# Two-layer transformer backbone with attention, gated linear attention and modulated feed-forward

A Trainium2 kernel in raw Bass, and a series of changes to it. Each change is traced through the code, then its result is given.

The kernel runs two layers over 512 tokens, the last blocks over 256 of them; a layer has feed-forward blocks, attention, gated linear attention heads and an output projection, with a modulated norm in front of its sub-blocks. The sync engine loads weight units into the two slots of `raw`; the scalar engine copies each unit to `WH`, the vector engine forms the remainder `WL`, and the tensor engine multiplies the high and low parts into the eight banks of `PS`. The scalar, vector and GpSimd engines do the norms, activations, gates and splits between the matmuls, partly in hardware loops and partly in unrolled code. Buffers of different phases share SBUF through nested allocation stacks. All ordering between engines is by explicit semaphores, such as `wl_ready` and `unit_done` per weight unit and `lg_done` and `o_done` per head.

## The inputs

The reference program's inputs, by name, type and shape:

~~~text
x: float32 [1, 256, 1024]
c: float32 [1, 1024]
ctx: float32 [1, 256, 1024]
c_ctx: float32 [1024]
w_mod: float32 [2, 1024, 9216]
b_mod: float32 [2, 9216]
norm_w: float32 [2, 3, 1024]
ffn1_w13: float32 [2, 1024, 5632]
ffn1_w2: float32 [2, 2816, 1024]
ffn2_w13: float32 [2, 1024, 5632]
ffn2_w2: float32 [2, 2816, 1024]
w_in: float32 [2, 1024, 6688]
q_norm_w: float32 [2, 128]
k_norm_w: float32 [2, 128]
attn_sink: float32 [2, 8]
gla_gate_w_fwd: float32 [2, 16, 512]
gla_gate_b_fwd: float32 [2, 512]
gla_gate_w_bwd: float32 [2, 16, 512]
gla_gate_b_bwd: float32 [2, 512]
gla_norm_w: float32 [2, 256]
w_branch_attn: float32 [2, 1024, 1024]
w_branch_gla: float32 [2, 1024, 1024]
w_out: float32 [2, 1024, 1024]
~~~

## The kernel

This version passes the check below. Parts that the changes do not touch are left out, as marked.

~~~python
from contextlib import ExitStack
import numpy as np
import concourse.bass as bass
import concourse.mybir as mybir
F32 = mybir.dt.float32
F32R = mybir.dt.float32r
U8 = mybir.dt.uint8
ALU = mybir.AluOpType
ACT = mybir.ActivationFunctionType
AX = mybir.AxisListType
P = 128
D = 1024
LN_EXP = "natural_log_exp_and_others"
KT = D // P
S = 256
T2 = 2 * S
NTB = T2 // P
DEPTH = 2
N_MOD = 9
EPS = 1e-6
D_FF = 2816
FT = D_FF // P
GROUPS = FT // 2
HEADS = 8
KVH = 2
GRP = HEADS // KVH
SCALE = P ** -0.5
GH = 4
DV = 256
RANK = 16
TEMP = 16.0
UW = 256
UN = KT * UW
COL = dict(ak=0, av=256, gk=512, gv=1024, lr=2048, aq=2080, gq=3104, gr=3616, ga=4640, gg=5664)
LEVELS = [64, 32, 16, 8, 4, 2, 1]
MOD_UNITS = N_MOD * D // UW
MOD_FIRST = 14
FFN_SEGMENTS = [[(11, 2)], [(11, 2)], [(7, 2), (4, 0)], [(11, 0)]]
def schedule():
    start, n = {}, 0
    def take(name, count):
        nonlocal n
        start[name] = n
        n += count
# ... lines 45 to 59 left out
START = schedule()
N_UNITS = START["end"]
def hybrid_backbone(nc, a, out):
    ctx = ExitStack()
    with ctx:
        def sb(name, shape, dt=F32, stack=ctx):
            return stack.enter_context(nc.sbuf_tensor(name, shape, dt))
        def sem(name):
            return ctx.enter_context(nc.semaphore(name))
        PS = ctx.enter_context(nc.psum_tensor("PS", [P, 8, 512], F32))
# ... lines 70 to 73 left out
        WH = sb("WH", [P, 2, UN], F32R)
        WL = sb("WL", [P, 2, UN], F32R)
# ... lines 76 to 79 left out
        Q_NORM, K_NORM, BIAS_F, BIAS_B, GLA_NORM = 0, 2, 4, 12, 20
# ... lines 81 to 87 left out
        amask = sb("amask", [P, 2, P])
        lmask = sb("lmask", [P, len(LEVELS), P], U8)
        negsink = sb("negsink", [P, DEPTH * HEADS])
        epsc = sb("epsc", [P, 2])
        gw = sb("gw", [32, 2, GH * P])
        coefA = sb("coefA", [P, KT, 2])
        coefG = sb("coefG", [P, KT, 2])
        rstd = sb("rstd", [P, T2])
        small = sb("small", [P, 64])
        with ExitStack() as r:
            sq = sb("sq", [P, KT, T2], stack=r)
        with ExitStack() as r:
            xin = sb("xin", [P, NTB, D], stack=r)
            rows = sb("rows", [P, 4, P], stack=r)
            xout = sb("xout", [P, S // P, D], stack=r)
            lmask_f = sb("lmask_f", [P, len(LEVELS), P], stack=r)
        with ExitStack() as r:
            hidH = sb("hidH", [P, FT, T2], F32R, stack=r)
            hidL = sb("hidL", [P, FT, T2], F32R, stack=r)
            sg = sb("sg", [P, 2, T2], stack=r)
            hf = sb("hf", [P, 2, T2], stack=r)
        with ExitStack() as r:
            actH = sb("actH", [P, KT, T2], F32R, stack=r)
            actL = sb("actL", [P, KT, T2], F32R, stack=r)
            with ExitStack() as r2:
                kH = sb("kH", [P, KVH, T2], F32R, stack=r2)
                kL = sb("kL", [P, KVH, T2], F32R, stack=r2)
                vH = sb("vH", [P, NTB, UW], F32R, stack=r2)
                vL = sb("vL", [P, NTB, UW], F32R, stack=r2)
                prob = sb("prob", [P, GRP, T2], stack=r2)
                ptH = sb("ptH", [P, NTB, GRP * P], F32R, stack=r2)
# ... lines 119 to 123 left out
            with ExitStack() as r2:
# ... lines 125 to 128 left out
                with ExitStack() as r3:
                    lrT = sb("lrT", [32, T2], stack=r3)
                    gkq = sb("gkq", [P, 2, 2, T2], stack=r3)
                    gvn = sb("gvn", [P, NTB, DV], stack=r3)
                    sgr = sb("sgr", [P, 2, T2], stack=r3)
                    b2 = sb("b2", [P, 2, T2], stack=r3)
                    dq = sb("dq", [P, 2, 2, T2], stack=r3)
                    A = sb("A", [P, T2], stack=r3)
                    khn = sb("khn", [P, 2, T2], stack=r3)
                    on = khn
                    st = sb("st", [P, 6, DV], stack=r3)
                    dec = sb("dec", [P, 2, NTB], stack=r3)
        const_in = sem("const_in")
        x_in = sem("x_in")
        rows_in = sem("rows_in")
# ... lines 144 to 182 left out
        qk_parts = sem("qk_parts")
        qk_rot = sem("qk_rot")
        qk_hi = sem("qk_hi")
        qk_ready = sem("qk_ready")
        at_score = sem("at_score")
        at_masked = sem("at_masked")
        at_max = sem("at_max")
        at_negmax = sem("at_negmax")
        ident_in = sem("ident_in")
        lmask_in = sem("lmask_in")
        lmask_ready = sem("lmask_ready")
        at_nm = sem("at_nm")
        at_exp = sem("at_exp")
        at_den = sem("at_den")
        at_rden = sem("at_rden")
        at_prob = sem("at_prob")
        at_t = sem("at_t")
        at_pth = sem("at_pth")
        at_ptl = sem("at_ptl")
        at_out = sem("at_out")
# ... lines 203 to 216 left out
        lg_ln = sem("lg_ln")
        lg_min = sem("lg_min")
        g_ready = sem("g_ready")
        b_ready = sem("b_ready")
# ... lines 221 to 241 left out
        wmod_d = [a["w_mod"][l].rearrange("(k p) c -> p k c", p=P) for l in range(DEPTH)]
        win_d = [a["w_in"][l].rearrange("(k p) c -> p k c", p=P) for l in range(DEPTH)]
        w13_d = [a[w][l].rearrange("(k p) c -> p k c", p=P) for l in range(DEPTH) for w in ("ffn1_w13", "ffn2_w13")]
        w2_d = [a[w][l].rearrange("(k p) c -> p k c", p=P) for l in range(DEPTH) for w in ("ffn1_w2", "ffn2_w2")]
        wba_d = [a["w_branch_attn"][l].rearrange("(k p) c -> p k c", p=P) for l in range(DEPTH)]
        wbg_d = [a["w_branch_gla"][l].rearrange("(k p) c -> p k c", p=P) for l in range(DEPTH)]
        wout_d = [a["w_out"][l].rearrange("(k p) c -> p k c", p=P) for l in range(DEPTH)]
        def tokens(k):
            return T2 if k < 3 else S
        def qtokens(l):
            return T2 if l == 0 else S
        SETS = [[(kv, qb) for kv in range(KVH) for qb in range(qtokens(l) // P)] for l in range(DEPTH)]
        set0 = [0, len(SETS[0])]
        tile0 = 10
        def keys(qb):
            return (0, NTB) if qb < 2 else (S, 2)
        def nbase(name):
            return START[name]
# ... lines 260 to 269 left out
        def _(sp):
# ... lines 271 to 275 left out
            for at, name in ((Q_NORM, "q_norm_w"), (K_NORM, "k_norm_w"), (BIAS_F, "gla_gate_b_fwd"),
                             (BIAS_B, "gla_gate_b_bwd"), (GLA_NORM, "gla_norm_w")):
                src = a[name].rearrange("l (r p) -> (l r) p", p=P)
                sp.dma_start(rows[64 + at:64 + at + src.shape[0], 3, :], src).then_inc(rows_in, 16)
            def load(n, slot, view, shape, pair=0):
                if pair == 0 and not (isinstance(n, int) and n < 2):
                    sp.wait_ge(wl_ready, n - 1)
                if pair == 1:
                    sp.wait_ge(wl_ready, n)
                dst = raw[:, slot, :].rearrange("p (k c) -> p k c", k=shape)
                sp.dma_start(dst, view).then_inc(raw_in[slot], 16)
            s0 = START["mod"]
            load(0, 0, wmod_d[0][:, :, 0:UW], KT)
            load(1, 1, wmod_d[0][:, :, UW:2 * UW], KT)
            sp.dma_start(xin[:, 0:2, :], a["x"][0].rearrange("(t p) d -> p t d", p=P)).then_inc(x_in, 16)
            sp.dma_start(xin[:, 2:4, :], a["ctx"][0].rearrange("(t p) d -> p t d", p=P)).then_inc(x_in, 16)
            for dst, name in ((ones, "c_ones"), (swap, "c_swap"), (ropeC, "c_cos"), (ropeS, "c_sin")):
                sp.dma_start(dst[:], a[name]).then_inc(const_in, 16)
            sp.dma_start(amask[:], a["c_amask"]).then_inc(const_in, 16)
            sp.dma_start(lmask_f[:], a["c_lmask"]).then_inc(lmask_in, 16)
            sp.dma_start(negsink[:], a["attn_sink"].rearrange("l h -> (l h)").partition_broadcast(P)).then_inc(sink_in, 16)
            with sp.Fori(1, MOD_FIRST // 2) as i:
                for s in range(2):
                    load(2 * i + s, s, wmod_d[0][:, :, bass.ds(sp.snap((2 * i + s) * UW), UW)], KT)
            def load_gates(l):
                sp.wait_ge(gw_zero, 1)
                if l:
                    sp.wait_ge(lg_done, GH * l)
                sp.dma_start(gw[0:RANK, 0, :], a["gla_gate_w_fwd"][l]).then_inc(gw_in, 16)
                sp.dma_start(gw[RANK:2 * RANK, 1, :], a["gla_gate_w_bwd"][l]).then_inc(gw_in, 16)
            for k in range(4):
                l = k // 2
                if k % 2 == 1:
                    n = START[("attn_proj", l)]
                    cols = [COL["av"], COL["ak"]] + [COL["aq"] + j * UW for j in range(4)]
                    for j, c in enumerate(cols):
                        load(n + j, (n + j) % 2, win_d[l][:, :, c:c + UW], KT)
                    n = START[("branch_a", l)]
                    with sp.Fori(0, 4) as i:
                        load(n + 2 * i, n % 2, win_d[l][:, :, bass.ds(sp.snap(COL["ga"] + i * UW), UW)], KT, 1)
                        load(n + 2 * i + 1, (n + 1) % 2, wba_d[l][:, :, bass.ds(sp.snap(i * UW), UW)], KT, 2)
                    load_gates(l)
                    n = START[("gla_proj", l)]
                    cols = [COL["lr"]]
                    for pr in range(2):
                        cols += [COL["gk"] + pr * UW, COL["gq"] + pr * UW]
                        for h in (2 * pr, 2 * pr + 1):
                            cols += [COL["gv"] + h * UW, COL["gr"] + h * UW]
                    for j, c in enumerate(cols):
                        load(n + j, (n + j) % 2, win_d[l][:, :, c:c + UW], KT)
                    n = START[("branch_g", l)]
                    with sp.Fori(0, 4) as i:
                        load(n + 2 * i, n % 2, win_d[l][:, :, bass.ds(sp.snap(COL["gg"] + i * UW), UW)], KT, 1)
                        load(n + 2 * i + 1, (n + 1) % 2, wbg_d[l][:, :, bass.ds(sp.snap(i * UW), UW)], KT, 2)
                    n = START[("out", l)]
                    with sp.Fori(0, 2) as i:
                        for s in range(2):
                            load(n + 2 * i + s, (n + s) % 2, wout_d[l][:, :, bass.ds(sp.snap((2 * i + s) * UW), UW)], KT)
                g0 = 0
                for s, (iters, fill) in enumerate(FFN_SEGMENTS[k]):
                    n, per = START[("ffn_in", k, s)], 2 + fill
                    with sp.Fori(0, iters) as i:
                        load(n + per * i, n % 2, w13_d[k][:, :, bass.ds(sp.snap(D_FF + (i + g0) * UW), UW)], KT, 1)
                        load(n + per * i + 1, (n + 1) % 2, w13_d[k][:, :, bass.ds(sp.snap((i + g0) * UW), UW)], KT, 2)
                        for f in range(fill):
                            q0 = MODQ0[(k, s)]
                            lm, c0 = divmod(q0, MOD_UNITS)
                            load(n + per * i + 2 + f, (n + f) % 2,
                                 wmod_d[lm][:, :, bass.ds(sp.snap((c0 + f + fill * i) * UW), UW)], KT)
                    g0 += iters
                n = START[("ffn_out", k)]
                with sp.Fori(0, GROUPS // 2) as i:
                    for s in range(2):
                        load(n + 2 * i + s, (n + s) % 2, w2_d[k][:, bass.ds(sp.snap((2 * i + s) * 2), 2), :], 2)
                load(n + GROUPS - 1, (n + GROUPS - 1) % 2, w2_d[k][:, FT - 2:FT, :], 2)
            sp.wait_ge(out_ready, 2)
            sp.dma_start(out[0].rearrange("(t p) d -> p t d", p=P), xout[:]).then_inc(out_in_dram, 16)
            sp.wait_ge(out_in_dram, 16)
        @block.gpsimd
        def _(pool):
# ... lines 356 to 358 left out
            def norm(n, T):
                pool.wait_ge(rstd_done, n + 1)
                for kt in range(KT):
                    nc.gpsimd.tensor_tensor(sq[:, kt, 0:T], xT[:, kt, 0:T], rstd[:, 0:T], ALU.mult).then_inc(xn_done, 1)
            def diffs(l, q):
                T = qtokens(l)
# ... lines 365 to 370 left out
                ins.then_inc(lv_diff, 1)
                for v, m in enumerate(LEVELS):
                    i = v + 1
                    if i >= 2:
# ... lines 375 to 393 left out
        def _(act):
            def prep(n, par):
                if isinstance(n, int) and n >= N_UNITS:
                    return
                act.wait_ge(raw_in[par], (n // 2 + 1) * 16 if isinstance(n, int) else 8 * (n - par) + 16)
                if not (isinstance(n, int) and n < 2):
                    act.wait_ge(unit_done, n - 1)
                nc.scalar.copy(WH[:, par, :], raw[:, par, :]).then_inc(wh_ready, 1)
            act.wait_ge(vec_t, 3)
            nc.scalar.activation(condT[:], PS[:, 7, 0:16].rearrange("p (c k) -> p c k", c=2), ACT.Silu).then_inc(cond_silu, 1)
            act.wait_ge(cond_silu, 1)
            nc.scalar.copy(cst[:, :, 0:2].rearrange("p k c -> p c k"), condT[:]).then_inc(cst_hi, 1)
            prep(0, 0)
            act.wait_ge(eps_ready, 1)
            with act.Fori(0, MOD_FIRST // 2) as i:
                for s in range(2):
                    prep(2 * i + s + 1, (s + 1) % 2)
            def norm(n, T, width=D):
                nc.scalar.preload_act_table_set(LN_EXP)
                for kt in range(KT):
                    act.wait_ge(x_ready, KT * n + kt + 1)
                    nc.scalar.activation(sq[:, kt, 0:T], xT[:, kt, 0:T], ACT.Square).then_inc(sq_done, 1)
                act.wait_ge(ss_done, n + 1)
                nc.scalar.activation(rstd[:, 0:T], PS[:, 0, 0:T], ACT.Ln, bias=epsc[:, 0:1], scale=1.0 / width).then_inc(ln_done, 1)
                act.wait_ge(ln_done, n + 1)
                nc.scalar.activation(rstd[:, 0:T], rstd[:, 0:T], ACT.Exp, scale=-0.5).then_inc(rstd_done, 1)
                for kt in range(KT):
                    act.wait_ge(hf_done, KT * n + kt + 1)
                    nc.scalar.copy(hH[:, kt, 0:T], sq[:, kt, 0:T]).then_inc(h_hi, 1)
            def ffn(k):
                T, g0 = tokens(k), GROUPS * k
                done = 0
                nc.scalar.preload_act_table(ACT.Silu)
                for s, (iters, fill) in enumerate(FFN_SEGMENTS[k]):
                    n, per = START[("ffn_in", k, s)], 2 + fill
                    gb = g0 + done
                    with act.Fori(0, iters) as i:
                        u = n + per * i
                        prep(u + 1, (n + 1) % 2)
                        act.wait_ge(unit_done, u + 1)
                        act.wait_ge(gated, gb + i)
                        nc.scalar.activation(sg[:, :, 0:T], PS[:, 0:2, 0:T], ACT.Silu).then_inc(silu_done, 1)
                        prep(u + 2, n % 2)
                        act.wait_ge(gated, gb + i + 1)
                        nc.scalar.copy(hidH[:, bass.ds(2 * (i + done), 2), 0:T], hf[:, :, 0:T]).then_inc(hid_hi, 1)
                        for f in range(fill):
                            prep(u + 3 + f, (n + 1 + f) % 2)
                    done += iters
                n = START[("ffn_out", k)]
                with act.Fori(0, GROUPS // 2) as i:
                    for s in range(2):
                        prep(n + 2 * i + s + 1, (n + s + 1) % 2)
                prep(n + GROUPS, (n + GROUPS) % 2)
            def qk_tiles(l, j):
                return [(tile0 * l + 2 * (j - 1) + e, T2 if j == 1 else qtokens(l)) for e in range(2)]
            def attn_proj(l):
                n = START[("attn_proj", l)]
                prep(n + 1, (n + 1) % 2)
                act.wait_ge(unit_done, n + 1)
                nc.scalar.copy(vH[:], PS[:, 0:2, :].rearrange("p a (b c) -> p (a b) c", c=UW)).then_inc(v_hi, 1)
                def squares(j):
                    act.wait_ge(unit_done, n + j + 1)
# ... lines 456 to 468 left out
                def split(j):
                    for e, (t, T) in enumerate(qk_tiles(l, j)):
                        act.wait_ge(qk_rot, t + 1)
                        dst = kH[:, e, 0:T] if j == 1 else actH[:, 2 * (j - 2) + e, 0:T]
                        nc.scalar.copy(dst, qn[:, e, 0:T]).then_inc(qk_hi, 1)
# ... lines 474 to 481 left out
            def attention(l):
# ... lines 483 to 494 left out
                for i, (kv, qb) in enumerate(sets):
                    k0, nkb = keys(qb)
                    act.wait_ge(at_t, A0 + i + 1)
                    nc.scalar.copy(ptH[:, 0:nkb, :], PS[:, 4:4 + nkb, :]).then_inc(at_pth, 1)
                    if i + 1 < len(sets):
                        exps(i + 1)
                    act.wait_ge(at_out, A0 + i + 1)
                    nc.scalar.copy(actH[:, GRP * kv:GRP * (kv + 1), qb * P:(qb + 1) * P],
                                   PS[:, 4, :].rearrange("p (g q) -> p g q", g=GRP)).then_inc(at_yh, 1)
            def branch(l, which):
                T = qtokens(l)
                n = START[(("branch_a", "branch_g")[which], l)]
                c0 = 8 * l + 4 * which
                nc.scalar.preload_act_table(ACT.Sigmoid)
                with act.Fori(0, 4) as i:
                    prep(n + 2 * i + 1, (n + 1) % 2)
                    act.wait_ge(unit_done, n + 2 * i + 1)
                    act.wait_ge(br_done, c0 + i)
                    nc.scalar.activation(gate[:, :, 0:T], PS[:, 0:2, 0:T], ACT.Sigmoid).then_inc(sig_done, 1)
                    prep(n + 2 * i + 2, n % 2)
            def gla_head(l, h, n):
                q, T = GH * l + h, qtokens(l)
                nb, c = T // P, 9 * (GH * l + h)
                nc.scalar.preload_act_table_set(LN_EXP)
                act.wait_ge(lg_done, q + 1)
                if q:
                    act.wait_ge(lv_exp, c)
                for d, at in ((0, BIAS_F), (1, BIAS_B)):
                    act.wait_ge(lg_min, 2 * q + d + 1)
                    nc.scalar.activation(b2[:, d, :], PS[:, 6 + d, :], ACT.Abs, bias=vecT[:, at + GH * l + h:at + GH * l + h + 1]).then_inc(lg_abs, 1)
                act.wait_ge(lg_abs, 2 * q + 2)
                nc.scalar.activation(b2[:], b2[:], ACT.Exp, scale=-1.0).then_inc(lg_exp, 1)
                act.wait_ge(lg_exp, q + 1)
                nc.scalar.activation(b2[:], b2[:], ACT.Ln, bias=epsc[:, 1:2]).then_inc(lg_ln, 1)
                prep(n + 1, (n + 1) % 2)
                act.wait_ge(b_ready, q + 1)
                bv = b2[:].rearrange("p d (n m) -> p d n m", m=P)
                if q:
                    act.wait_ge(st_step, 6 * q)
                nc.scalar.activation(dec[:, 0, :], bv[:, 0, :, P - 1], ACT.Exp, scale=1.0 / TEMP)
                nc.scalar.activation(dec[:, 1, :], bv[:, 1, :, 0], ACT.Exp, scale=1.0 / TEMP)
                act.wait_ge(lv_diff, 8 * q + 1)
                nc.scalar.activation(dq[:, 0, :, :], dq[:, 0, :, :], ACT.Exp, scale=1.0 / TEMP).then_inc(lv_exp, 1)
                act.wait_ge(diag_mm, q + 1)
                if q:
                    act.wait_ge(o_done, q)
                nc.scalar.activation(A[:, 0:T], PS[:, 5, 0:T], ACT.Copy, scale=2.0).then_inc(diag_ready, 1)
                for i in range(1, 8):
                    act.wait_ge(lv_diff, 8 * q + i + 1)
                    nc.scalar.activation(dq[:, i % 2, :, 0:T], dq[:, i % 2, :, 0:T], ACT.Exp, scale=1.0 / TEMP).then_inc(lv_exp, 1)
                    if i == 1:
                        act.wait_ge(lv_mm, 8 * q + 1)
                        nc.scalar.copy(khn[:], PS[:, 6:8, :]).then_inc(kh_ready, 1)
                        act.wait_ge(unit_done, n + 1)
                        nc.scalar.copy(gvn[:], PS[:, 0:2, :].rearrange("p a (b c) -> p (a b) c", c=DV)).then_inc(v_gla, 1)
                    if i == 3:
                        prep(n + 2, n % 2)
                act.wait_ge(lv_mm, 8 * q + 7)
                nc.scalar.activation(dq[:, 0, :, 0:T], b2[:, :, 0:T], ACT.Exp, scale=1.0 / TEMP).then_inc(lv_exp, 1)
                act.wait_ge(unit_done, n + 2)
                if q:
                    act.wait_ge(yg_f, 2 * q)
                nc.scalar.activation(sgr[:, :, 0:T], PS[:, 2:4, 0:T], ACT.Silu).then_inc(r_ready, 1)
                nc.scalar.preload_act_table_set(LN_EXP)
                act.wait_ge(o_done, q + 1)
                for b in range(nb):
                    nc.scalar.activation(khn[:, b // 2, b % 2 * DV:b % 2 * DV + DV], PS[:, 6 + b // 2, b % 2 * DV:b % 2 * DV + DV],
                                         ACT.Square, accum_out=small[:, 32 + b:33 + b]).then_inc(o_sq, 1)
                oq = o_sq_base(l, h) + nb
                act.wait_ge(o_sq, oq)
                nc.scalar.activation(small[:, 36:36 + nb], small[:, 32:32 + nb], ACT.Ln, bias=epsc[:, 0:1], scale=1.0 / DV).then_inc(o_ln, 1)
                act.wait_ge(o_ln, q + 1)
                nc.scalar.activation(small[:, 40:40 + nb], small[:, 36:36 + nb], ACT.Exp, scale=-0.5).then_inc(o_rs, 1)
                for e in range(2):
                    act.wait_ge(yg_f, 2 * q + e + 1)
                    nc.scalar.copy(actH[:, 2 * h + e, 0:T], dq[:, 1, e, 0:T]).then_inc(yg_hi, 1)
            def o_sq_base(l, h):
                return (GH * NTB + 2 * h) if l else NTB * h
            def gla(l):
# ... lines 574 to 578 left out
                for pr in range(2):
                    for z in range(2):
                        T = T2 if z == 0 else qtokens(l)
# ... lines 582 to 592 left out
            def merge_split(l):
                T = qtokens(l)
                act.wait_ge(br_done, 8 * (l + 1))
                for kt in range(KT):
                    nc.scalar.copy(actH[:, kt, 0:T], merged[:, kt, 0:T]).then_inc(m_hi, 1)
            def out_proj(l):
                n = START[("out", l)]
                for j in range(4):
                    prep(n + j + 1, (n + j + 1) % 2)
# ... lines 602 to 615 left out
        def _(dve):
            def prep(n, par):
                if isinstance(n, int) and n >= N_UNITS:
                    return
                dve.wait_ge(wh_ready, n + 1)
                nc.vector.tensor_tensor(WL[:, par, :], raw[:, par, :], WH[:, par, :].bitcast(F32), ALU.subtract).then_inc(wl_ready, 1)
# ... lines 622 to 627 left out
            dve.wait_ge(cst_hi, 1)
            nc.vector.tensor_tensor(cst[:, :, 2:4].rearrange("p k c -> p c k"), condT[:],
                                    cst[:, :, 0:2].rearrange("p k c -> p c k").bitcast(F32), ALU.subtract).then_inc(cst_ready, 1)
            prep(0, 0)
            for kt in range(KT):
                dve.wait_ge(x_t, kt + 1)
                nc.vector.tensor_copy(xT[:, kt, :], PS[:, kt, :]).then_inc(x_ready, 1)
            dve.wait_ge(sink_in, 16)
            nc.vector.tensor_scalar(negsink[:], negsink[:], -1.0, None, ALU.mult)
            dve.wait_ge(lmask_in, 16)
            nc.vector.tensor_copy(lmask[:], lmask_f[:]).then_inc(lmask_ready, 1)
            def mod_post(n, q, par):
                dve.wait_ge(unit_done, n + 1)
                dve.wait_ge(mod_done, q)
                ps = PS[:, 4 + par, 0:8].rearrange("p (m c) -> p m c", m=2)
                tmp = small[:, 48:52].rearrange("p (m c) -> p m c", m=2)
                nc.vector.tensor_tensor(tmp, ps[:, :, 0:2], bmodT[:, bass.ds(2 * q, 2)].unsqueeze(2).to_broadcast([P, 2, 2]), ALU.add).then_inc(mod_part, 1)
                dve.wait_ge(mod_part, q + 1)
                nc.vector.tensor_tensor(mod[:, bass.ds(2 * q, 2), :], tmp, ps[:, :, 2:4], ALU.add).then_inc(mod_done, 1)
            with dve.Fori(0, MOD_FIRST // 2) as i:
                for s in range(2):
                    prep(2 * i + s + 1, (s + 1) % 2)
                    mod_post(2 * i + s, 2 * i + s, s)
            def modcol(l, j):
                return mod[:, (N_MOD * l + j) * KT:(N_MOD * l + j + 1) * KT, :]
            def norm(n, T):
                l, j = divmod(n, 3)
                dve.wait_ge(mod_done, mods_before_norm(n))
                dve.wait_ge(x_ready, KT * (n + 1))
                nw = nwT[:, n * KT:(n + 1) * KT].unsqueeze(2).to_broadcast([P, KT, 2])
                nc.vector.scalar_tensor_tensor(coefA[:], modcol(l, 3 * j + 1), 1.0, nw, ALU.add, ALU.mult)
                nc.vector.tensor_scalar(coefG[:], modcol(l, 3 * j + 2), 1.0 if j == 1 else 0.5, None, ALU.mult).then_inc(coef_ready, 1)
                dve.wait_ge(coef_ready, n + 1)
                shift = modcol(l, 3 * j)
                def lo(kt):
                    dve.wait_ge(h_hi, KT * n + kt + 1)
                    nc.vector.tensor_tensor(hL[:, kt, 0:T], sq[:, kt, 0:T], hH[:, kt, 0:T].bitcast(F32), ALU.subtract).then_inc(h_ready, 1)
                for kt in range(KT):
                    dve.wait_ge(xn_done, KT * n + kt + 1)
                    for c in range(T // S):
                        ins = nc.vector.tensor_scalar(sq[:, kt, c * S:(c + 1) * S], sq[:, kt, c * S:(c + 1) * S],
                                                      coefA[:, kt, c:c + 1], shift[:, kt, c:c + 1], ALU.mult, ALU.add)
                    ins.then_inc(hf_done, 1)
                    if kt:
                        lo(kt - 1)
                lo(KT - 1)
# ... lines 674 to 679 left out
            def ffn(k):
                T, g0 = tokens(k), GROUPS * k
                done = 0
                for s, (iters, fill) in enumerate(FFN_SEGMENTS[k]):
                    n, per = START[("ffn_in", k, s)], 2 + fill
                    gb = g0 + done
                    with dve.Fori(0, iters) as i:
                        u = n + per * i
                        prep(u + 1, (n + 1) % 2)
                        prep(u + 2, n % 2)
                        dve.wait_ge(unit_done, u + 2)
                        dve.wait_ge(silu_done, gb + i + 1)
                        dve.wait_ge(hid_lo, gb + i)
                        nc.vector.tensor_tensor(hf[:, :, 0:T], sg[:, :, 0:T], PS[:, 2:4, 0:T], ALU.mult).then_inc(gated, 1)
                        if fill:
                            prep(u + 3, (n + 1) % 2)
                        dve.wait_ge(hid_hi, gb + i + 1)
                        nc.vector.tensor_tensor(hidL[:, bass.ds(2 * (i + done), 2), 0:T], hf[:, :, 0:T],
                                                hidH[:, bass.ds(2 * (i + done), 2), 0:T].bitcast(F32), ALU.subtract).then_inc(hid_lo, 1)
                        for f in range(fill):
                            if f:
                                prep(u + 3 + f, (n + 1 + f) % 2)
                            mod_post(u + 2 + f, MODQ0[(k, s)] + fill * i + f, (n + f) % 2)
                    done += iters
                n = START[("ffn_out", k)]
                with dve.Fori(0, GROUPS // 2) as i:
                    for s in range(2):
                        prep(n + 2 * i + s + 1, (n + s + 1) % 2)
                prep(n + GROUPS, (n + GROUPS) % 2)
                dve.wait_ge(unit_done, n + GROUPS)
                residual(None, T)
            def qk_tiles(l, j):
                return [(tile0 * l + 2 * (j - 1) + e, T2 if j == 1 else qtokens(l)) for e in range(2)]
            def attn_proj(l):
                n = START[("attn_proj", l)]
                prep(n + 1, (n + 1) % 2)
                dve.wait_ge(v_hi, l + 1)
                nc.vector.tensor_tensor(vL[:], PS[:, 0:2, :].rearrange("p a (b c) -> p (a b) c", c=UW),
                                        vH[:].bitcast(F32), ALU.subtract).then_inc(v_ready, 1)
                def normed(j):
# ... lines 720 to 746 left out
            def attention(l):
# ... lines 748 to 762 left out
                def masked(l, i):
                    return sum(qb < 2 for s in SETS[:l] for _, qb in s) + sum(qb < 2 for _, qb in SETS[l][:i])
                maxima(0)
                for i, (kv, qb) in enumerate(sets):
# ... lines 767 to 774 left out
                    ins.then_inc(at_prob, 1)
                    if i + 1 < len(sets):
                        maxima(i + 1)
                    dve.wait_ge(at_pth, A0 + i + 1)
# ... lines 779 to 783 left out
            def branch(l, which):
                T = qtokens(l)
# ... lines 786 to 800 left out
            def gla_head(l, h, n):
# ... lines 802 to 805 left out
                for d, at in ((0, BIAS_F), (1, BIAS_B)):
                    nc.vector.tensor_scalar(dq[:, 0, d, :], PS[:, 6 + d, :], vecT[:, at + GH * l + h:at + GH * l + h + 1], 0.0,
                                            ALU.add, ALU.min).then_inc(lg_min, 1)
                dve.wait_ge(lg_ln, q + 1)
                nc.vector.tensor_tensor(dq[:, 0, :, :], dq[:, 0, :, :], b2[:], ALU.subtract).then_inc(g_ready, 1)
# ... lines 811 to 829 left out
                def state(which):
# ... lines 831 to 835 left out
                    blk = ((2, 3, 0), (3, 2, 1))[d][s]
                    src = PS[:, d, DV:2 * DV] if s == 1 else PS[:, 5, d * DV:(d + 1) * DV]
                    nc.vector.scalar_tensor_tensor(st[:, which, :], st[:, which - 1, :], dec[:, d, blk:blk + 1], src,
                                                   ALU.mult, ALU.add).then_inc(st_step, 1)
# ... lines 840 to 859 left out
                for b in range(nb):
                    ins = nc.vector.tensor_scalar(on[:, b // 2, b % 2 * DV:b % 2 * DV + DV], PS[:, 6 + b // 2, b % 2 * DV:b % 2 * DV + DV],
                                                  small[:, 40 + b:41 + b], None, ALU.mult)
                ins.then_inc(on_ready, 1)
# ... lines 864 to 883 left out
            def merge_split(l):
                T = qtokens(l)
                for kt in range(KT):
                    dve.wait_ge(m_hi, KT * l + kt + 1)
                    nc.vector.tensor_tensor(actL[:, kt, 0:T], merged[:, kt, 0:T], actH[:, kt, 0:T].bitcast(F32), ALU.subtract).then_inc(m_ready, 1)
            def out_proj(l):
                n = START[("out", l)]
                for j in range(4):
                    prep(n + j + 1, (n + j + 1) % 2)
                dve.wait_ge(unit_done, n + 4)
                residual(None, qtokens(l))
# ... lines 895 to 911 left out
        def _(pe):
            mm = nc.tensor.matmul
            def mm3(o, wh, wl, ah, al, start, stop):
                mm(o, wh, ah, start=start, stop=False)
                mm(o, wh, al, start=False, stop=False)
                return mm(o, wl, ah, start=False, stop=stop)
            def weights(par):
                return (WH[:, par, :].rearrange("p (k c) -> p k c", k=KT), WL[:, par, :].rearrange("p (k c) -> p k c", k=KT))
# ... lines 920 to 929 left out
            def unit_rows(n, par, bank, between=None):
                pe.wait_ge(wl_ready, n + 1)
                wh, wl = weights(par)
                for b in range(NTB):
                    o = PS[:, bank + b // 2, b % 2 * UW:b % 2 * UW + UW]
                    for kt in range(KT):
                        ah, al = hH[:, kt, b * P:(b + 1) * P], hL[:, kt, b * P:(b + 1) * P]
# ... lines 937 to 942 left out
            def unit_mod(n, q, par):
                pe.wait_ge(wl_ready, n + 1)
                if not (isinstance(q, int) and q < 2):
                    pe.wait_ge(mod_done, q - 1)
                wh, wl = weights(par)
                for m in range(2):
                    o = PS[:, 4 + par, 4 * m:4 * m + 4]
                    for kt in range(KT):
                        mm(o, wh[:, kt, m * P:(m + 1) * P], cst[:, kt, :], start=kt == 0, stop=False)
                        ins = mm(o, wl[:, kt, m * P:(m + 1) * P], cst[:, kt, :], start=False, stop=kt == KT - 1)
                ins.then_inc(unit_done, 1)
# ... lines 954 to 965 left out
                    ins = nc.tensor.transpose(PS[:, kt, t * P:(t + 1) * P], xin[:, t, kt * P:(kt + 1) * P], ident[:])
                ins.then_inc(x_t, 1)
            pe.wait_ge(cst_ready, 1)
            pe.wait_ge(x_ready, KT)
            unit_mod(0, 0, 0)
            unit_mod(1, 1, 1)
            with pe.Fori(1, MOD_FIRST // 2) as i:
                for s in range(2):
                    unit_mod(2 * i + s, 2 * i + s, s)
            pe.wait_ge(const_in, 16 * 5)
            def norm(n, T):
                for kt in range(KT):
                    pe.wait_ge(sq_done, KT * n + kt + 1)
                    ins = mm(PS[:, 0, 0:T], ones[:], sq[:, kt, 0:T], start=kt == 0, stop=kt == KT - 1)
                ins.then_inc(ss_done, 1)
                pe.wait_ge(h_ready, KT * n + KT)
            def ffn(k):
                T, g0 = tokens(k), GROUPS * k
                done = 0
                for s, (iters, fill) in enumerate(FFN_SEGMENTS[k]):
                    n, per = START[("ffn_in", k, s)], 2 + fill
                    gb = g0 + done
                    with pe.Fori(0, iters) as i:
                        u = n + per * i
                        pe.wait_ge(silu_done, gb + i)
                        unit_cols(u, n % 2, 0, hH, hL, T)
                        pe.wait_ge(gated, gb + i)
                        unit_cols(u + 1, (n + 1) % 2, 2, hH, hL, T)
                        for f in range(fill):
                            unit_mod(u + 2 + f, MODQ0[(k, s)] + fill * i + f, (n + f) % 2)
                    done += iters
                n = START[("ffn_out", k)]
                pe.wait_ge(gated, g0 + GROUPS)
                pe.wait_ge(mod_done, {0: MOD_UNITS, 1: MOD_UNITS + 22}.get(k, 2 * MOD_UNITS))
                def unit_down(u, par, first, last):
                    pe.wait_ge(wl_ready, n + u + 1)
                    pe.wait_ge(hid_lo, g0 + u + 1)
                    wh = WH[:, par, :].rearrange("p (k c) -> p k c", k=2)
                    wl = WL[:, par, :].rearrange("p (k c) -> p k c", k=2)
                    for e in range(2):
                        ah = hidH[:, bass.ds(2 * u + e, 1), 0:T].rearrange("p a t -> p (a t)")
                        al = hidL[:, bass.ds(2 * u + e, 1), 0:T].rearrange("p a t -> p (a t)")
                        for m in range(KT):
                            ins = mm3(PS[:, m, 0:T], wh[:, e, m * P:(m + 1) * P], wl[:, e, m * P:(m + 1) * P], ah, al,
                                      first and e == 0, last and e == 1)
                    ins.then_inc(unit_done, 1)
                unit_down(0, n % 2, True, False)
                with pe.Fori(0, (GROUPS - 3) // 2) as i:
                    for s in range(2):
                        unit_down(2 * i + s + 1, (n + s + 1) % 2, False, False)
                unit_down(GROUPS - 2, (n + GROUPS - 2) % 2, False, False)
                unit_down(GROUPS - 1, (n + GROUPS - 1) % 2, False, True)
            def qk_tiles(l, j):
                return [(tile0 * l + 2 * (j - 1) + e, T2 if j == 1 else qtokens(l)) for e in range(2)]
# ... lines 1020 to 1029 left out
                def swaps(j):
                    for e, (t, T) in enumerate(qk_tiles(l, j)):
                        pe.wait_ge(qk_n, t + 1)
                        mm(PS[:, 2 * (j % 3) + e, 0:S], swap[:], qn[:, e, 0:S], start=True, stop=True).then_inc(qk_swap, 1)
# ... lines 1034 to 1044 left out
            def attention(l):
# ... lines 1046 to 1060 left out
                for i, (kv, qb) in enumerate(sets):
                    k0, nkb = keys(qb)
                    if i + 1 < len(sets):
                        scores(i + 1)
                    pe.wait_ge(at_prob, A0 + i + 1)
# ... lines 1066 to 1077 left out
            def branch(l, which):
                T = qtokens(l)
                n = START[(("branch_a", "branch_g")[which], l)]
                c0 = 8 * l + 4 * which
                if which == 0:
                    pe.wait_ge(at_yl, set0[l] + len(SETS[l]))
                else:
                    pe.wait_ge(yg_ready, GH * (l + 1))
# ... lines 1086 to 1090 left out
            def gla_head(l, h, n):
# ... lines 1092 to 1124 left out
                def updates():
# ... lines 1126 to 1128 left out
                    for d, blocks in ((0, (2, 3, 0)), (1, (3, 2, 1))):
                        for s, b in enumerate(blocks):
                            o = PS[:, d, s * DV:(s + 1) * DV] if s < 2 else PS[:, 5, d * DV:(d + 1) * DV]
                            ins = mm(o, khn[:, d, b * P:(b + 1) * P], gvn[:, b, :], start=True, stop=True)
                    ins.then_inc(u_done, 1)
                logits()
# ... lines 1135 to 1146 left out
                for b in range(nb):
                    o = PS[:, 6 + b // 2, b % 2 * DV:b % 2 * DV + DV]
                    blk = slice(b * P, (b + 1) * P)
                    parts = [(A[:, blk], gvn[:, b, :])]
# ... lines 1151 to 1155 left out
                    for z, (lhs, rhs) in enumerate(parts):
                        ins = mm(o, lhs, rhs, start=z == 0, stop=z == len(parts) - 1)
                ins.then_inc(o_done, 1)
                pe.wait_ge(on_ready, q + 1)
                for e in range(2):
                    for b in range(nb):
                        ins = nc.tensor.transpose(PS[:, 6 + e, b * P:(b + 1) * P],
                                                  on[:, b // 2, b % 2 * DV + e * P:b % 2 * DV + (e + 1) * P], ident[:])
                ins.then_inc(ot_done, 1)
            def gla(l):
# ... lines 1166 to 1180 left out
            def out_proj(l):
                T = qtokens(l)
# ... lines 1183 to 1203 left out
_INPUTS = ["x", "ctx", "w_mod", "b_mod", "norm_w", "ffn1_w13", "ffn1_w2", "ffn2_w13", "ffn2_w2", "w_in", "q_norm_w",
           "k_norm_w", "attn_sink", "gla_gate_w_fwd", "gla_gate_b_fwd", "gla_gate_w_bwd", "gla_gate_b_bwd", "gla_norm_w",
           "w_branch_attn", "w_branch_gla", "w_out"]
def shape_constants():
    p = np.arange(P)
    tok = np.arange(S)
    half, quarter = P // 2, P // 4
    grid_w = 64
    inv_freq = (np.float32(10000.0) ** (-np.arange(0, half, 2, dtype=np.float32) / np.float32(half))).astype(np.float32)
    pos = np.where((p < half)[:, None], (tok // grid_w)[None, :], (tok % grid_w)[None, :]).astype(np.float32)
    angle = (pos * inv_freq[p % quarter][:, None]).astype(np.float32)
    sign = np.where(p % half < quarter, -1.0, 1.0).astype(np.float32)[:, None]
    swap = np.zeros((P, P), np.float32)
    swap[p, np.where(p % half < quarter, p + quarter, p - quarter)] = 1.0
    q, k = p[:, None], p[None, :]
    amask = np.stack([np.where(k <= q, 0.0, -1e30), np.where(k >= q, 0.0, -1e30)], 1).astype(np.float32)
    lmask = np.stack([((q // (2 * m) == k // (2 * m)) & (q // m != k // m)) for m in LEVELS], 1).astype(np.float32)
    return {"c_ident": np.eye(P, dtype=np.float32), "c_ones": np.ones((P, P), np.float32), "c_swap": swap,
            "c_cos": np.cos(angle).astype(np.float32), "c_sin": (np.sin(angle) * sign).astype(np.float32),
            "c_amask": amask, "c_lmask": lmask}
def kernel(**inputs):
    import concourse.bacc as bacc
    from concourse.bass_utils import run_bass_kernel_spmd
    nc = bacc.Bacc("TRN2", target_bir_lowering=False, num_devices=1)
    arrays = {n: np.ascontiguousarray(inputs[n]) for n in _INPUTS}
    arrays["cond_rows"] = np.concatenate([np.asarray(inputs["c"]).reshape(KT, P), np.asarray(inputs["c_ctx"]).reshape(KT, P)])
    arrays.update(shape_constants())
    aps = {n: nc.dram_tensor(f"in_{n}", v.shape, mybir.dt.from_np(v.dtype), kind="ExternalInput").ap() for n, v in arrays.items()}
    out = nc.dram_tensor("out_x", (1, S, D), F32, kind="ExternalOutput").ap()
# ... lines 1233 to 1236 left out
~~~

## The check

Each version is built for the chip and then run in the instruction-level simulator with its race detector on. The run must end, and the outputs must be finite and agree with the reference within bounds. A version can fail by a data race (a PSUM bank conflict among them), a semaphore race, a deadlock, NaN or inf, wrong values, a read of memory that it has not written, or a refusal by the build. The simulator fills memory that was never written with NaN and refuses most reads of bytes that still belong to an earlier tile.

## Change 1, to the kernel above

~~~diff
--- before.py
+++ after.py
@@ -423,7 +423,6 @@
             def ffn(k):
                 T, g0 = tokens(k), GROUPS * k
                 done = 0
-                nc.scalar.preload_act_table(ACT.Silu)
                 for s, (iters, fill) in enumerate(FFN_SEGMENTS[k]):
                     n, per = START[("ffn_in", k, s)], 2 + fill
                     gb = g0 + done
@@ -505,7 +504,6 @@
                 T = qtokens(l)
                 n = START[(("branch_a", "branch_g")[which], l)]
                 c0 = 8 * l + 4 * which
-                nc.scalar.preload_act_table(ACT.Sigmoid)
                 with act.Fori(0, 4) as i:
                     prep(n + 2 * i + 1, (n + 1) % 2)
                     act.wait_ge(unit_done, n + 2 * i + 1)
@@ -515,7 +513,6 @@
             def gla_head(l, h, n):
                 q, T = GH * l + h, qtokens(l)
                 nb, c = T // P, 9 * (GH * l + h)
-                nc.scalar.preload_act_table_set(LN_EXP)
                 act.wait_ge(lg_done, q + 1)
                 if q:
                     act.wait_ge(lv_exp, c)
~~~

The change deletes the scalar engine's `preload_act_table(ACT.Silu)` in `ffn`, `preload_act_table(ACT.Sigmoid)` in `branch` and the first `preload_act_table_set(LN_EXP)` in `gla_head`. Two things are to be checked: whether every pass of the `act.Fori` loops in `ffn` and `branch` runs its activation with a table set that holds it, and whether `Abs`, `Exp` and `Ln` on `b2` do likewise in every `gla_head`.

The `act.Fori` loops of `ffn` make 11, 11, 7 + 4 and 11 passes over `FFN_SEGMENTS`, and each pass runs one `Silu` into `sg` among copies. The loop of `branch` makes 4 passes with one `Sigmoid` into `gate`. The deleted calls stood outside these loops, named no tensor and carried no `then_inc`, so `silu_done` and `sig_done` still rise once per pass. The Trainium skill's "ScalarE: Activation LUTs" states that a back-end pass puts a table load before every activation that needs one. The set therefore follows the activation, and a pass entered with another set active loads its own first.

In `gla_head`, `Abs` runs twice, then `Exp`, then `Ln`, all on `b2`. `lg_abs` rises by 2 per head against the wait for `2 * q + 2`, and `lg_exp` by 1 against `q + 1`, so each in-place step follows the one before. These waits never involved the preload. The pass supplies the tables here too, and one set holds both `Exp` and `Ln`.

Verdict: it passes the check.

Result: the version passed the check.

## Change 2, to the kernel above

~~~diff
--- before.py
+++ after.py
@@ -520,7 +520,6 @@
                 if q:
                     act.wait_ge(lv_exp, c)
                 for d, at in ((0, BIAS_F), (1, BIAS_B)):
-                    act.wait_ge(lg_min, 2 * q + d + 1)
                     nc.scalar.activation(b2[:, d, :], PS[:, 6 + d, :], ACT.Abs, bias=vecT[:, at + GH * l + h:at + GH * l + h + 1]).then_inc(lg_abs, 1)
                 act.wait_ge(lg_abs, 2 * q + 2)
                 nc.scalar.activation(b2[:], b2[:], ACT.Exp, scale=-1.0).then_inc(lg_exp, 1)
@@ -555,10 +554,9 @@
                 if q:
                     act.wait_ge(yg_f, 2 * q)
                 nc.scalar.activation(sgr[:, :, 0:T], PS[:, 2:4, 0:T], ACT.Silu).then_inc(r_ready, 1)
-                nc.scalar.preload_act_table_set(LN_EXP)
                 act.wait_ge(o_done, q + 1)
                 for b in range(nb):
-                    nc.scalar.activation(khn[:, b // 2, b % 2 * DV:b % 2 * DV + DV], PS[:, 6 + b // 2, b % 2 * DV:b % 2 * DV + DV],
+                    nc.scalar.activation(khn[:, 0, b % 2 * DV:b % 2 * DV + DV], PS[:, 6 + b // 2, b % 2 * DV:b % 2 * DV + DV],
                                          ACT.Square, accum_out=small[:, 32 + b:33 + b]).then_inc(o_sq, 1)
                 oq = o_sq_base(l, h) + nb
                 act.wait_ge(o_sq, oq)
~~~

In `gla_head` on the scalar engine, the change removes the `lg_min` wait and the second `LN_EXP` preload, and points every `Square` output at `khn[:, 0]`. Two things are to be checked: whether the `Abs` accesses to `PS[:, 6 + d, :]` and `b2` are safe beside the vector engine's `lg_min` instructions, and whether `Square` outputs of different `b` may share columns of `khn[:, 0]`.

`PS` is `[P, 8, 512]` in fp32, so `PS[:, 6 + d, :]` is all of bank 6 or bank 7 on 128 partitions. The scalar engine's `Abs` reads it, and so does the vector engine's `tensor_scalar` into `dq[:, 0, d, :]`, which counts `lg_min`. `b2` is not what the `lg_min` wait guarded: that `tensor_scalar` does not touch it, and the printed vector read of `b2` waits for `lg_ln`. For `q = 0` the one wait of the head left before `Abs` is `act.wait_ge(lg_done, q + 1)`. It tells that the head's logits are in PSUM, not that the vector engine has read them. `Abs` for `d = 0` can thus read bank 6 during the vector read. The Trainium skill's "PSUM — Partial Sum Buffer" counts two engines' reads of one bank and quadrant as a collision that returns wrong data.

In layer 0, `nb` is 4, so the `Square` of `b = 0` and `b = 2` both write `khn[:, 0, 0:256]`, with no wait between them. Whether or not that sharing is allowed, these writes are issued after `o_done`, later in the head, so the bank conflict is met first.

Verdict: it fails with a data race.

Result: the version failed with a data race.

~~~text
PsumBankConflict: PSUM bank conflict (core 0): Activation READ(PS) and the earlier DVE READ(PS) both use PSUM bank 6, partitions 0-31, and nothing orders them: the earlier instruction is DVE instruction #412 and engine Activation is only synchronized with DVE instructions through #410. Two engines may not access one 2048-byte PSUM bank within the same 32-partition quadrant at the same time, reads included and whether or not their bytes overlap (here partitions 0-127 on DVE and 0-127 on Activation): the bank is one single-ported RAM per partition and the hardware does not arbitrate. On trn2 the NEFF runs to completion and NRT reports TRAINIUM_NC_ERROR_TYPE_PSUM_COLLISION (NRT_EXEC_COMPLETED_WITH_ERR, code 1004), a colliding read can return corrupted data and a colliding Activation or DVE write is mostly dropped; measured for every pairing of a PE write, an Activation read or write and a DVE read or write in one block, clean across quadrants and across banks. Order the two with a semaphore wait, or put them on different banks. (neuron-cc's scheduler fences such pairs, in a pass concourse does not run; Tile serializes the accesses to each PSUM bank.)
[cut]
~~~

## Change 3, on top of change 1

~~~diff
--- before.py
+++ after.py
@@ -10,7 +10,6 @@
 AX = mybir.AxisListType
 P = 128
 D = 1024
-LN_EXP = "natural_log_exp_and_others"
 KT = D // P
 S = 256
 T2 = 2 * S
@@ -189,8 +188,6 @@
         at_max = sem("at_max")
         at_negmax = sem("at_negmax")
         ident_in = sem("ident_in")
-        lmask_in = sem("lmask_in")
-        lmask_ready = sem("lmask_ready")
         at_nm = sem("at_nm")
         at_exp = sem("at_exp")
         at_den = sem("at_den")
@@ -292,7 +289,7 @@
             for dst, name in ((ones, "c_ones"), (swap, "c_swap"), (ropeC, "c_cos"), (ropeS, "c_sin")):
                 sp.dma_start(dst[:], a[name]).then_inc(const_in, 16)
             sp.dma_start(amask[:], a["c_amask"]).then_inc(const_in, 16)
-            sp.dma_start(lmask_f[:], a["c_lmask"]).then_inc(lmask_in, 16)
+            sp.dma_start(lmask[:], a["c_lmask"]).then_inc(const_in, 16)
             sp.dma_start(negsink[:], a["attn_sink"].rearrange("l h -> (l h)").partition_broadcast(P)).then_inc(sink_in, 16)
             with sp.Fori(1, MOD_FIRST // 2) as i:
                 for s in range(2):
@@ -409,7 +406,6 @@
                 for s in range(2):
                     prep(2 * i + s + 1, (s + 1) % 2)
             def norm(n, T, width=D):
-                nc.scalar.preload_act_table_set(LN_EXP)
                 for kt in range(KT):
                     act.wait_ge(x_ready, KT * n + kt + 1)
                     nc.scalar.activation(sq[:, kt, 0:T], xT[:, kt, 0:T], ACT.Square).then_inc(sq_done, 1)
@@ -552,7 +548,6 @@
                 if q:
                     act.wait_ge(yg_f, 2 * q)
                 nc.scalar.activation(sgr[:, :, 0:T], PS[:, 2:4, 0:T], ACT.Silu).then_inc(r_ready, 1)
-                nc.scalar.preload_act_table_set(LN_EXP)
                 act.wait_ge(o_done, q + 1)
                 for b in range(nb):
                     nc.scalar.activation(khn[:, b // 2, b % 2 * DV:b % 2 * DV + DV], PS[:, 6 + b // 2, b % 2 * DV:b % 2 * DV + DV],
@@ -631,8 +626,6 @@
                 nc.vector.tensor_copy(xT[:, kt, :], PS[:, kt, :]).then_inc(x_ready, 1)
             dve.wait_ge(sink_in, 16)
             nc.vector.tensor_scalar(negsink[:], negsink[:], -1.0, None, ALU.mult)
-            dve.wait_ge(lmask_in, 16)
-            nc.vector.tensor_copy(lmask[:], lmask_f[:]).then_inc(lmask_ready, 1)
             def mod_post(n, q, par):
                 dve.wait_ge(unit_done, n + 1)
                 dve.wait_ge(mod_done, q)
@@ -969,7 +962,7 @@
             with pe.Fori(1, MOD_FIRST // 2) as i:
                 for s in range(2):
                     unit_mod(2 * i + s, 2 * i + s, s)
-            pe.wait_ge(const_in, 16 * 5)
+            pe.wait_ge(const_in, 16 * 6)
             def norm(n, T):
                 for kt in range(KT):
                     pe.wait_ge(sq_done, KT * n + kt + 1)
@@ -1214,7 +1207,7 @@
     swap[p, np.where(p % half < quarter, p + quarter, p - quarter)] = 1.0
     q, k = p[:, None], p[None, :]
     amask = np.stack([np.where(k <= q, 0.0, -1e30), np.where(k >= q, 0.0, -1e30)], 1).astype(np.float32)
-    lmask = np.stack([((q // (2 * m) == k // (2 * m)) & (q // m != k // m)) for m in LEVELS], 1).astype(np.float32)
+    lmask = np.stack([((q // (2 * m) == k // (2 * m)) & (q // m != k // m)) for m in LEVELS], 1).astype(np.uint8)
     return {"c_ident": np.eye(P, dtype=np.float32), "c_ones": np.ones((P, P), np.float32), "c_swap": swap,
             "c_cos": np.cos(angle).astype(np.float32), "c_sin": (np.sin(angle) * sign).astype(np.float32),
             "c_amask": amask, "c_lmask": lmask}
~~~

The change loads `lmask` directly as uint8 under `const_in`, drops the `lmask_f` copy with its two semaphores, and removes `LN_EXP` with its remaining preloads. Two things are to be checked: whether every read of `lmask` is ordered after its DMA by the `const_in` count of `16 * 6`, and whether the activations of `norm` and `gla_head` each run with a table set that holds them.

Six DMAs now count `const_in`: `ones`, `swap`, `ropeC`, `ropeS`, `amask` and `lmask`. They add 6 × 16 = 96, and `pe.wait_ge(const_in, 16 * 6)` needs all of it. The source is `.astype(np.uint8)` and `lmask` is `U8`, so the transfer needs no cast. On the tensor engine that wait stands before every `norm`, whose matmuls lead to `ss_done`. The scalar engine waits for `ss_done` and counts `rstd_done`, GpSimd waits for that and counts `xn_done`, and the vector engine waits for `xn_done`. The masks are built one per entry of `LEVELS`, whose steps, counted by `lv_diff`, belong to the GLA heads. The heads follow `ffn` of `k = 0` and the first `norm` that feeds it, so reads of `lmask` there stand behind the landed DMA.

`norm` runs `Square`, `Ln` and `Exp`; `gla_head` runs the same three after its `Silu`. The removed preloads counted no semaphore, and the waits on `ss_done`, `ln_done`, `o_sq` and `o_ln` remain. A back-end pass puts a table load before each activation that needs one, so each finds its set.

Verdict: it passes the check.

Result: the version passed the check.

## Change 4, to the kernel above

~~~diff
--- before.py
+++ after.py
@@ -335,8 +335,8 @@
                 for s, (iters, fill) in enumerate(FFN_SEGMENTS[k]):
                     n, per = START[("ffn_in", k, s)], 2 + fill
                     with sp.Fori(0, iters) as i:
-                        load(n + per * i, n % 2, w13_d[k][:, :, bass.ds(sp.snap(D_FF + (i + g0) * UW), UW)], KT, 1)
-                        load(n + per * i + 1, (n + 1) % 2, w13_d[k][:, :, bass.ds(sp.snap((i + g0) * UW), UW)], KT, 2)
+                        load(n + per * i, n % 2, w13_d[k][:, :, bass.ds(sp.snap(D_FF + (i + g0) * UW), UW)], KT)
+                        load(n + per * i + 1, (n + 1) % 2, w13_d[k][:, :, bass.ds(sp.snap((i + g0) * UW), UW)], KT)
                         for f in range(fill):
                             q0 = MODQ0[(k, s)]
                             lm, c0 = divmod(q0, MOD_UNITS)
@@ -409,7 +409,6 @@
                 for s in range(2):
                     prep(2 * i + s + 1, (s + 1) % 2)
             def norm(n, T, width=D):
-                nc.scalar.preload_act_table_set(LN_EXP)
                 for kt in range(KT):
                     act.wait_ge(x_ready, KT * n + kt + 1)
                     nc.scalar.activation(sq[:, kt, 0:T], xT[:, kt, 0:T], ACT.Square).then_inc(sq_done, 1)
~~~

The change gives both `w13_d` loads of the feed-forward loop the default `pair` of `load`, so each waits for `wl_ready` at its own unit minus one, and removes the preload in the scalar engine's `norm`. Two things are to be checked: whether that wait covers the last readers of `raw[:, slot, :]`, and whether `Square`, `Ln` and `Exp` in `norm` run with a table set that holds them.

With `pair == 0`, `load` waits for `wl_ready` at `n - 1`; the exemption for units below 2 needs an integer, and here the unit depends on the loop register. `wl_ready` rises once per unit, on the vector subtraction that reads `raw[:, par, :]`. That subtraction first waits for `wh_ready` at `n + 1`, counted by the scalar copy out of the same slot. A count of u - 1 therefore means that both engines have read units 0 to u - 2. `per` is 4 or 2, so unit u stays in slot `n % 2`, last used by unit u - 2. The second load, u + 1, waits for u, which covers unit u - 1 in the other slot. Both waits concern units loaded earlier on the same queue, and the old code already waited for u in front of both loads, so neither wait needs anything that the passing kernel did not need there.

In `norm`, `Square`, `Ln` and `Exp` count `sq_done`, `ln_done` and `rstd_done`; the preload counted nothing. A back-end pass puts a table load before every activation that needs one, so a set left by an earlier `Silu` is replaced before `Ln` runs.

Verdict: it passes the check.

Result: the version passed the check.

## Change 5, on top of change 3

~~~diff
--- before.py
+++ after.py
@@ -99,7 +99,6 @@
             xin = sb("xin", [P, NTB, D], stack=r)
             rows = sb("rows", [P, 4, P], stack=r)
             xout = sb("xout", [P, S // P, D], stack=r)
-            lmask_f = sb("lmask_f", [P, len(LEVELS), P], stack=r)
         with ExitStack() as r:
             hidH = sb("hidH", [P, FT, T2], F32R, stack=r)
             hidL = sb("hidL", [P, FT, T2], F32R, stack=r)
@@ -322,8 +321,8 @@
                         load(n + j, (n + j) % 2, win_d[l][:, :, c:c + UW], KT)
                     n = START[("branch_g", l)]
                     with sp.Fori(0, 4) as i:
-                        load(n + 2 * i, n % 2, win_d[l][:, :, bass.ds(sp.snap(COL["gg"] + i * UW), UW)], KT, 1)
-                        load(n + 2 * i + 1, (n + 1) % 2, wbg_d[l][:, :, bass.ds(sp.snap(i * UW), UW)], KT, 2)
+                        load(n + 2 * i, n % 2, win_d[l][:, :, bass.ds(sp.snap(COL["gg"] + i * UW), UW)], KT)
+                        load(n + 2 * i + 1, (n + 1) % 2, wbg_d[l][:, :, bass.ds(sp.snap(i * UW), UW)], KT)
                     n = START[("out", l)]
                     with sp.Fori(0, 2) as i:
                         for s in range(2):
@@ -332,8 +331,8 @@
                 for s, (iters, fill) in enumerate(FFN_SEGMENTS[k]):
                     n, per = START[("ffn_in", k, s)], 2 + fill
                     with sp.Fori(0, iters) as i:
-                        load(n + per * i, n % 2, w13_d[k][:, :, bass.ds(sp.snap(D_FF + (i + g0) * UW), UW)], KT, 1)
-                        load(n + per * i + 1, (n + 1) % 2, w13_d[k][:, :, bass.ds(sp.snap((i + g0) * UW), UW)], KT, 2)
+                        load(n + per * i, n % 2, w13_d[k][:, :, bass.ds(sp.snap(D_FF + (i + g0) * UW), UW)], KT)
+                        load(n + per * i + 1, (n + 1) % 2, w13_d[k][:, :, bass.ds(sp.snap((i + g0) * UW), UW)], KT)
                         for f in range(fill):
                             q0 = MODQ0[(k, s)]
                             lm, c0 = divmod(q0, MOD_UNITS)
~~~

The change deletes the `lmask_f` allocation and gives the `branch_g` and `w13_d` loads the default `pair` of `load`, so each waits for `wl_ready` at its own unit minus one. Two things are to be checked: whether no instruction names `lmask_f` or depends on the space it held, and whether the `wl_ready` waits cover the last readers of `raw[:, slot, :]` before each load overwrites it.

In the version it starts from, the `c_lmask` DMA writes `lmask` itself and the vector copy out of `lmask_f` is gone, so the buffer has neither writer nor reader. It is the last allocation of its stack. `xin`, `rows` and `xout` are allocated before it, and the stack closes before `hidH` is allocated. No buffer is placed above its 7 × 128 × 4 = 3584 bytes while it lives, so no address depends on it.

Each unit's `wl_ready` increment is on the vector subtraction that reads `raw[:, par, :]`, after a wait for `wh_ready` at `n + 1`, which the scalar copy from that slot counts. `wl_ready >= u - 1` thus means that units 0 to u - 2 have left `raw`. In `branch_g` the unit advances by 2 per pass, and in the `w13_d` loop by `per`, 4 or 2, so unit u keeps slot `n % 2`, last held by u - 2. The second load waits for u, which covers u - 1 in slot `(n + 1) % 2`. Those units were loaded earlier on the same queue, and before the change the first load already waited for u, so the waits close no circle.

Verdict: it passes the check.

Result: the version passed the check.
